# A change to a kernel

A Trainium2 kernel in Tile. Each change is traced through the code before it is run; then its result is given, and at the end why.

## The inputs

From the reference program:

~~~python
D_MODEL = 2048
BATCH = 1
SEQ = 512
DEPTH = 1
GRID_W = 64
CTX_LEN = 256
EPS = 1e-6
N_MOD = 6
RW_HEAD_DIM = 64
RW_WIDTH = D_MODEL // 2
RW_HEADS = RW_WIDTH // RW_HEAD_DIM
DECAY_LORA = 64
AAA_LORA = 64
GATE_LORA = 160
LNX_EPS = 64e-5
RW_STATE_COLS = 2 * RW_WIDTH + 2 * DECAY_LORA + 2 * AAA_LORA
RW_COLS = RW_STATE_COLS + RW_WIDTH + GATE_LORA
RET_WIDTH = D_MODEL - RW_WIDTH
RET_HEADS = 8
RET_HEAD_DIM = RET_WIDTH // RET_HEADS
RET_CHUNK = 128
ROPE_BASE = 10000.0
RET_STATE_COLS = 2 * RET_WIDTH
RET_COLS = 4 * RET_WIDTH
P_IN = RW_COLS + RET_COLS
D_MIX = RW_WIDTH + RET_WIDTH
D_FF = 5632
kernel_name = 'hybrid_rwkv7_retention_convglu_dit'
_first_inputs = setup_inputs
~~~

The reference program's inputs, by name, type and shape:

~~~text
x: float32 [1, 512, 2048]
c: float32 [1, 2048]
ctx: float32 [1, 256, 2048]
c_ctx: float32 [2048]
w_ada: float32 [1, 2048, 12288]
b_ada: float32 [1, 12288]
norm_pre_mix: float32 [1, 2048]
norm_post_mix: float32 [1, 2048]
norm_pre_ffn: float32 [1, 2048]
norm_post_ffn: float32 [1, 2048]
w_in: float32 [1, 2048, 7584]
rw_conv: float32 [1, 3, 3488]
rw_w0: float32 [1, 2, 1024]
rw_w_up: float32 [1, 2, 64, 1024]
rw_a0: float32 [1, 2, 1024]
rw_a_up: float32 [1, 2, 64, 1024]
rw_g_up: float32 [1, 160, 1024]
rw_k_k: float32 [1, 1024]
rw_k_a: float32 [1, 1024]
rw_r_k: float32 [1, 16, 64]
rw_lnx_w: float32 [1, 1024]
rw_lnx_b: float32 [1, 1024]
w_out: float32 [1, 2048, 2048]
ffn_w_gate: float32 [1, 2048, 5632]
ffn_w_up: float32 [1, 2048, 5632]
ffn_conv: float32 [1, 3, 3, 5632]
ffn_conv_b: float32 [1, 5632]
ffn_w_down: float32 [1, 5632, 2048]
~~~

## The kernel

This version passes the check below. Parts that the changes do not touch are left out, as marked.

~~~python
import math
from contextlib import ExitStack
from itertools import chain
import numpy as np
import concourse.bass as bass
from concourse import mybir
F32 = mybir.dt.float32
F32R = mybir.dt.float32r
AF = mybir.ActivationFunctionType
ALU = mybir.AluOpType
PSUM = bass.MemoryType.PSUM
DRAM = bass.MemoryType.DRAM
D = 2048
KT = D // 128
L = 512
LC = 256
NP = 8
NH = 8
NF = 44
NQ = 4
FQ = NF // NQ
CDEC = math.exp(-0.5)
T_WD, T_AD, T_K, T_V, T_R, T_G0, T_RK, T_RV, T_RQ, T_RG = 16, 17, 0, 8, 18, 26, 27, 35, 43, 51
PK_K, PK_A, PR_K, PLNW, PLNB, PW0, PA0, PNPRE, PNPOST, PFPRE, PFPOST, PCONV, PFCB, PFCW, PBADA = range(15)
PLEN = [NP, NP, NP, NP, NP, 2 * NP, 2 * NP, KT, KT, KT, KT, 28 * 3, NF, NF * 9, 96]
POFF = np.concatenate([[0], np.cumsum(PLEN)]).tolist()
NPAR = POFF[-1]
TILES = [0, 0, 5, 5, 7, 7, 7, 7, 6, 6, 4]
SRAW = 8
SW = 2
SPART = 9
SADA = 5
LOOK = 2
CTILES = 13
SPANS = [78.0, 90.0, 45.0]
Y = dict(p0=2, p1=1, d0=4, d1=1, d2=2, b=1, s0=0.8, s1=3, s2=2, s3=2, c0=1, c1=1, c2=1.5, c3=1.5, o0=1, o1=1, o2=4)
HEADS = [2, 2]
class Obj:
    pass
def flat(ap):
    return ap.rearrange("p s t -> p (s t)")
def pull(steps, n=None):
    while n is None or n > 0:
        if next(steps, True):
            return
        n = n and n - 1
def drain(steps):
    for _ in steps:
        pass
class Kernel:
    def __init__(self, tc, a, out):
        self.tc, self.nc, self.a, self.out = tc, tc.nc, a, out
        self.es = ExitStack()
    def pool(self, es, name, bufs=1, **kw):
        return es.enter_context(self.tc.tile_pool(name=name, bufs=bufs, **kw))
    def bank(self):
        return self.ps_rw.tile([128, 512], F32, name="bank")
    def gbank(self):
        return self.ps_g.tile([128, 512], F32, name="gbank")
    def obank(self):
        return self.ps_out.tile([128, 512], F32, name="obank")
    def cbank(self):
        return self.ps_c.tile([128, 512], F32, name="bank")
    def t2(self):
        return self.work.tile([128, 520], F32, name="t2", bufs=self.nt2)
    def o2(self):
        return self.work.tile([128, 512], F32, name="o2", bufs=2)
    def t4(self):
        return self.work.tile([128, 1024], F32, name="t4", bufs=2)
    def t1(self):
        return self.work.tile([128, 256], F32, name="t1", bufs=2)
    def sv(self):
        return self.work.tile([128, 2, 2, 128], F32, name="sv", bufs=3)
    def w(self):
        return self.work.tile([128, 256], F32, name="w", bufs=self.nw)
    def part(self, src, pool, bufs, rawp=None):
        nc, w = self.nc, SW if rawp else self.wk
        n, m = src.shape[1:]
        raw = (rawp or self.wp).tile([128, w, 128], F32, name="raw", bufs=SRAW if rawp else self.rbufs)
        nc.sync.dma_start(raw[:, 0:n, 0:m], src)
        hi = pool.tile([128, w, 128], F32R, name="whi", bufs=bufs)
        lo = pool.tile([128, w, 128], F32R, name="wlo", bufs=bufs)
        nc.scalar.copy(hi[:, 0:n, 0:m], raw[:, 0:n, 0:m])
        nc.vector.tensor_tensor(lo[:, 0:n, 0:m], raw[:, 0:n, 0:m], hi[:, 0:n, 0:m].bitcast(F32), op=ALU.subtract)
        return hi[:, :, 0:m], lo[:, :, 0:m]
    def weights(self, src, nk, pool=None):
        for k0 in range(0, nk, self.wk):
            n = min(self.wk, nk - k0)
            hi, lo = self.part(src[:, k0:k0 + n], pool or self.wp, self.wbufs)
            for k in range(n):
                yield k0 + k, hi[:, k], lo[:, k]
    def gemm(self, src, nk, xh, xl):
        m = src.shape[2]
        ps = self.gbank()
        n = xh(0).shape[1]
        o = ps[0:m, 0:n]
        for k, hi, lo in self.weights(src, nk):
            self.nc.tensor.matmul(o, hi, xh(k), start=(k == 0), stop=False)
            self.nc.tensor.matmul(o, hi, xl(k), start=False, stop=False)
            self.nc.tensor.matmul(o, lo, xh(k), start=False, stop=(k == nk - 1))
        return o
    def stream(self, srcs):
# ... lines 103 to 105 left out
        def load():
            src = next(blocks, None)
            if src is not None:
                n, m = src.shape[1:]
                raw = self.wp.tile([128, w, 128], F32, name="raw", bufs=self.rbufs)
                nc.sync.dma_start(raw[:, 0:n, 0:m], src)
                raws.append((raw, n, m))
        def cut():
            if raws:
                raw, n, m = raws.pop(0)
                hi = self.wp.tile([128, w, 128], F32R, name="whi", bufs=self.wbufs)
                lo = self.wp.tile([128, w, 128], F32R, name="wlo", bufs=self.wbufs)
                nc.scalar.copy(hi[:, 0:n, 0:m], raw[:, 0:n, 0:m])
                nc.vector.tensor_tensor(lo[:, 0:n, 0:m], raw[:, 0:n, 0:m], hi[:, 0:n, 0:m].bitcast(F32), op=ALU.subtract)
                parts.append((hi, lo, n, m))
                load()
        for _ in range(self.rbufs):
            load()
        for _ in range(self.wbufs - 1):
            cut()
        while parts:
            hi, lo, n, m = parts.pop(0)
            for k in range(n):
                if k == 1:
                    cut()
                yield hi[:, k, 0:m], lo[:, k, 0:m]
    def split(self, src, hi, lo, bias=None):
        nc = self.nc
        if bias is None:
            nc.scalar.copy(hi, src)
            nc.vector.tensor_tensor(lo, src, hi.bitcast(F32), op=ALU.subtract)
        else:
            nc.scalar.activation(hi, src, AF.Identity, bias=bias)
            nc.vector.scalar_tensor_tensor(lo, src, bias, hi.bitcast(F32), op0=ALU.add, op1=ALU.subtract)
    def par(self, i, n=None):
        return self.prm[:, POFF[i]:POFF[i + 1]]
    def run(self):
        with ExitStack() as es:
            self.cp = self.pool(es, "const")
            self.dr = self.pool(es, "dram", space=DRAM)
            with ExitStack() as esw, ExitStack() as es1, ExitStack() as esx:
# ... lines 147 to 152 left out
                self.lo = [[self.keep.tile([128, n], F32, name=f"{c}{n}") for c in ("tw", "ta")] for n in (LC, L)]
# ... lines 154 to 177 left out
    def mixers(self, es, esw, esx, whole):
# ... lines 179 to 185 left out
        self.wst = self.stream([self.win(t) for ts, _ in ctx + tiles for t in ts])
        steps = [lambda b=b: self.context(b) for b in range(nc_)] + [lambda p=p: self.latent(p) for p in range(NP)]
        for ts, f in ctx[:2]:
            drain(f())
        ctx = ctx[2:]
        esa, ada = ExitStack(), iter(())
        B = steps[0]()
        drain(self.rw_prep(B))
        for i, n in enumerate(TILES):
            last = i == len(TILES) - 1
            if i < 2:
                todo = (ctx[:CTILES], ctx[CTILES:])[i]
            else:
                todo, tiles = (tiles, []) if last else (tiles[:n], tiles[n:])
            n, gone, done = KT * sum(len(ts) for ts, _ in todo), 0, 0.0
            todo = chain.from_iterable(f() for _, f in todo)
            span = SPANS[0] if B.r is None else SPANS[2] if last else SPANS[1]
            nxt = None
            if last:
                work = self.rw_fill(B)
            else:
                nxt = steps[i + 1]()
                work = chain(self.rw_fill(B), self.rw_chain(B))
            for t in work:
                done += t
                while gone < n and gone + 1 <= done / span * n:
                    next(todo)
                    gone += 1
                    if gone % 5 == 0:
                        pull(ada, 1)
            if i == 1:
                drain(todo)
                gone = n
                esx.close()
                ap = self.pool(esa, "ada2", side="right", reuse_waits="tile")
                ada = chain(self.ada_rest(ap, 0, 1, 2), self.ada_rest(ap, 1, 1, 2))
            if not last:
                if i == nc_ - 1:
                    esc.close()
                    self.work, self.nt2 = self.pool(es, "work", reuse_waits="tile"), 8
                    self.nw = 3
                    bw = self.bw = self.pool(es, "batch0", reuse_waits="tile")
                old, B = B, nxt
                work = self.rw_prep(B)
                if old.r is not None:
                    work = chain(work, self.rw_out(old))
                for t in work:
                    done += t
                    while gone < n and gone + 1 <= done / span * n:
                        next(todo)
                        gone += 1
                        if gone % 5 == 0:
                            pull(ada, 1)
            drain(todo)
        pull(ada)
        esa.close()
        px = len(TILES) - 1 - nc_
        esw.close()
        with ExitStack() as es1:
            bws = [bw, self.pool(es1, "batch1", side="right", reuse_waits="tile")]
            self.rp = self.pool(es1, "ret", side="right", reuse_waits="tile")
            self.lp = self.rp
            self.rope, heads = None, 0
            left = NP - px
            for i in range(left):
                drain(self.rw_chain(B))
                old = B
                if i + 1 < left:
                    self.bw = bws[(i + 1) % 2]
                    B = self.latent(px + i + 1)
                    drain(self.rw_prep(B))
                    drain(self.rw_fill(B))
                drain(self.rw_out(old))
                for h in range(HEADS[i]):
                    self.retention(heads, 0)
                    heads += 1
        es.close()
        with ExitStack() as es1:
            self.ps_g = self.pool(es1, "ps_g3", bufs=4, space=PSUM)
            self.ps_rw = self.pool(es1, "ps_r3", bufs=4, space=PSUM)
            self.fp = self.pool(whole, "ffn_h", side="right", reuse_waits="tile")
            self.rope, self.rp = None, self.pool(es1, "ret2", reuse_waits="tile")
            self.oh = [self.fp.tile([128, L], F32R, name=f"hh{k}") for k in range(KT)]
            self.ol = [self.fp.tile([128, L], F32R, name=f"hl{k}") for k in range(KT)]
            for k in range(NP + heads):
                t = self.rp.tile([128, L], F32, name="om", bufs=4)
                self.nc.sync.dma_start(t, self.o_mix[k])
                self.split(t, self.oh[k], self.ol[k])
            for h in range(heads, NH):
                self.retention(h, 1)
    def const(self, name, pool=None, dtype=F32):
        src = self.a[name]
        t = (pool or self.cp).tile(list(src.shape), dtype, name="c_" + name)
        self.nc.sync.dma_start(t, src)
        return t
    def setup(self):
        nc = self.nc
        self.cc = self.const("cc")
        self.prm = self.const("prm")
        self.ident = self.const("ident")
        self.sel = self.const("sel")
        self.ones = self.cp.tile([128, 128], F32, name="ones")
        nc.vector.memset(self.ones, 1.0)
        self.eps = self.cp.tile([128, 1], F32, name="eps")
        nc.vector.memset(self.eps, 1e-6)
        self.sc = self.cp.tile([128, KT, 32], F32, name="sc")
        nc.vector.memset(self.sc, 0.0)
        nc.scalar.activation(self.sc[:, :, 0:2], self.cc, AF.Silu)
        self.s1 = self.cp.tile([128, KT, 2], F32, name="s1")
        self.sh1 = self.cp.tile([128, KT, 2], F32, name="sh1")
        self.mod = self.cp.tile([128, 4, KT], F32, name="mod")
        self.conv_w = self.par(PCONV).rearrange("p (t w) -> p t w", w=3)
        self.states = self.dr.tile([NP, 64, 2, 128], F32, name="states")
        self.kv_c = self.dr.tile([2, NP, 128, LC], F32, name="kv_c")
        self.kvr = self.dr.tile([3, NP, 128, L], F32, name="kvr")
        self.ret_s = self.dr.tile([NH, 128, 2, 128], F32, name="ret_s")
        self.ret_t = self.dr.tile([4, NH, 128, L], F32, name="ret_t")
        self.o_mix = self.dr.tile([KT, 128, L], F32, name="o_mix")
    def rw_setup(self):
        nc, P = self.nc, self.rcon
        self.ident2 = self.const("ident2", P)
        self.ones_blk = self.const("ones_blk", P)
        self.centre = self.const("centre", P)
        self.smask = self.const("smask", P)
        self.cmask = self.const("cmask", P)
        self.rdec = self.const("rdec", P)
        self.k_k, self.k_a, self.r_k = self.par(PK_K), self.par(PK_A), self.par(PR_K)
        self.lnx_w, self.lnx_b = self.par(PLNW), self.par(PLNB)
        self.kah = P.tile([128, NP], F32, name="kah")
        self.kam = P.tile([128, NP], F32, name="kam")
        self.w0h = P.tile([128, 2, NP], F32, name="w0h")
        self.a0h = P.tile([128, 2, NP], F32, name="a0h")
# ... lines 318 to 321 left out
        self.eps12 = P.tile([128, 1], F32, name="eps12")
        nc.vector.memset(self.eps12, 1e-12)
        self.epslnx = P.tile([128, 1], F32, name="epslnx")
        nc.vector.memset(self.epslnx, 64e-5)
        self.sg0 = P.tile([128, L], F32, name="sg0")
        t = P.tile([128, L], F32, name="sg1")
        self.sg1, self.v1 = t[0:32], t
    def ada_block(self, pool, src, tag="ada", bufs=3):
        nc = self.nc
        ps = self.bank()
        for k0 in range(0, KT, 4):
            w = pool.tile([128, 4, 256], F32, name=tag, bufs=bufs)
# ... lines 334 to 338 left out
        t = pool.tile([128, 256], F32, name=tag + "_t", bufs=2)
# ... lines 340 to 344 left out
    def rstd(self, pool, ss, n, width, name):
        nc = self.nc
        r = pool.tile([128, n], F32, name=name)
        nc.scalar.activation(r, ss, AF.Sqrt, scale=1.0 / width, bias=self.eps)
        nc.vector.reciprocal(r, r)
        return r
    def start(self):
        nc, a, sp = self.nc, self.a, self.sp
        xs, rs = [], []
        for pool, name, n, tag in ((self.xc, "ctxT", LC, "cl"), (self.xp, "xT", L, "xl")):
            ps = self.gbank()
            raw = []
            for k in range(KT):
                t = pool.tile([128, n], F32, name=f"{tag}r{k}", tag=f"{tag}{k}")
                nc.sync.dma_start(t, a[name][:, k])
                sq = sp.tile([128, L], F32, name="sq", bufs=2)[:, 0:n]
                nc.scalar.activation(sq, t, AF.Square)
                nc.tensor.matmul(ps[:, 0:n], self.ones, sq, start=(k == 0), stop=(k == KT - 1))
                raw.append(t)
            xs.append(raw)
            rs.append(self.rstd(sp, ps[:, 0:n], n, D, f"r{n}"))
        b = self.par(PBADA).rearrange("p (m k) -> p m k", m=6)
        npre = self.par(PNPRE)
        tiles = (T_WD, T_AD, T_K, T_V)
        pl = [self.gbank() for _ in range(3)] + [self.bank()]
        pc = [self.bank() for _ in range(2)]
        self.xh, self.xl, self.xch, self.xcl = [], [], [], []
        def mod(k):
            pt = self.ada_block(sp, a["ada1"][k], bufs=SADA)
            nc.vector.tensor_scalar(self.sh1[:, k], pt[:, 0:2], b[:, 0, k:k + 1], None, op0=ALU.add)
            t = sp.tile([128, 2], F32, name="sc1", bufs=2)
            nc.vector.tensor_scalar(t, pt[:, 2:4], b[:, 1, k:k + 1], 1.0, op0=ALU.add, op1=ALU.add)
            nc.vector.tensor_scalar(self.s1[:, k], t, npre[:, k:k + 1], None, op0=ALU.mult)
            for i, (pool, n, c, his, los) in enumerate(((self.xc, LC, "c", self.xch, self.xcl), (self.xp, L, "x", self.xh, self.xl))):
                y = sp.tile([128, L], F32, name="y", bufs=2)[:, 0:n]
                nc.vector.scalar_tensor_tensor(y, xs[i][k], self.s1[:, k, 1 - i:2 - i], rs[i], op0=ALU.mult, op1=ALU.mult)
                his.append(pool.tile([128, n], F32R, name=f"{c}h{k}"))
                los.append(pool.tile([128, n], F32R, name=f"{c}l{k}", tag=f"{c}l{k}"))
                self.split(y, his[k], los[k], bias=self.sh1[:, k, 1 - i:2 - i])
        for k in range(LOOK):
            mod(k)
        for k in range(KT):
            if k % SW == 0:
                ws = [self.part(a["w_in"][tile][:, k:k + SW], sp, SPART, sp) for tile in tiles]
            if k + LOOK < KT:
                mod(k + LOOK)
            for i in range(len(tiles)):
                hi, lo = (w[:, k % SW] for w in ws[i])
                for o, xh, xl, first, last in ((pl[i], self.xh[k], self.xl[k], True, True),
                                               (pc[i // 2][:, LC * (i % 2):LC * (i % 2) + LC], self.xch[k], self.xcl[k], i % 2 == 0, i % 2 == 1)):
                    nc.tensor.matmul(o, hi, xh, start=(first and k == 0), stop=False)
                    nc.tensor.matmul(o, hi, xl, start=False, stop=False)
                    nc.tensor.matmul(o, lo, xh, start=False, stop=(last and k == KT - 1))
        for ctx in (True, False):
            for i in range(2):
                self.lora(ctx, i, pc[0][:, LC * i:LC * i + LC] if ctx else pl[i])
            for i in range(2):
                self.rw_store(ctx, i, 0, pc[1][:, LC * i:LC * i + LC] if ctx else pl[2 + i])
    def proj(self, ctx):
        xh, xl = (self.xch, self.xcl) if ctx else (self.xh, self.xl)
        ps = self.gbank()
        for k in range(KT):
            hi, lo = next(self.wst)
            o = ps[0:hi.shape[1], 0:xh[0].shape[1]]
            self.nc.tensor.matmul(o, hi, xh[k], start=(k == 0), stop=False)
            self.nc.tensor.matmul(o, hi, xl[k], start=False, stop=False)
            self.nc.tensor.matmul(o, lo, xh[k], start=False, stop=(k == KT - 1))
            if k < KT - 1:
                yield
        return o
    def win(self, tile):
        return self.a["w_g1"] if tile is None else self.a["w_in"][tile]
    def conv3(self, ps, out, ci):
        nc = self.nc
        m, n = out.shape
        w = self.conv_w[0:m, ci]
        nc.scalar.activation(out, ps, AF.Copy, scale=w[:, 1:2])
        nc.vector.scalar_tensor_tensor(out[:, 1:n], ps[:, 0:n - 1], w[:, 0:1], out[:, 1:n], op0=ALU.mult, op1=ALU.add)
        nc.vector.scalar_tensor_tensor(out[:, 0:n - 1], ps[:, 1:n], w[:, 2:3], out[:, 0:n - 1], op0=ALU.mult, op1=ALU.add)
    def ev(self):
        return self.wp.tile([128, L], F32, name="ev", bufs=2)
    def lora(self, ctx, i, ps):
        nc = self.nc
        n = LC if ctx else L
        dst = self.lo[0 if ctx else 1][i]
        if i == 1:
            self.conv3(ps, dst, T_AD)
        else:
            t = self.ev()[:, 0:n]
            self.conv3(ps, t, T_WD)
            nc.scalar.activation(dst, t, AF.Tanh)
    def rw_store(self, ctx, i, p, ps):
        t = self.ev()[:, 0:(LC if ctx else L)]
        self.conv3(ps, t, (T_K, T_V, T_R)[i] + p)
        self.nc.sync.dma_start(self.kv_c[i, p] if ctx else self.kvr[i, p], t)
    def rw_load(self, ctx, i, groups):
        t = self.work.tile([128, 8, 64], F32, name="kvr"[i])
        for s0, n, p in groups:
            self.nc.sync.dma_start(flat(t[:, s0:s0 + n]), self.kv_c[i, p] if ctx else self.kvr[i, p])
        return t
    def context(self, b):
        B = Obj()
        B.groups = [(0, 4, 2 * b), (4, 4, 2 * b + 1)]
        B.r, B.first, B.own = None, True, True
        B.tw = lambda d, s0, n: self.lo[0][0][64 * d:64 * d + 64]
        B.ta = lambda d, s0, n: self.lo[0][1][64 * d:64 * d + 64]
        return B
    def latent_tiles(self):
        def rw(p, i):
            return ((T_K, T_V, T_R)[i] + p,), lambda: self.rw_proj(False, i, p)
        tiles = [rw(0, 2)] + [((t,), lambda i=i: self.latent_gate(i)) for i, t in enumerate((T_G0, None))]
        tiles += [rw(p, i) for p in range(1, NP) for i in range(3)]
        return tiles + [(((T_RK, T_RV, T_RQ, T_RG)[i] + h,), lambda h=h, i=i: self.latent_ret(h, i)) for h in range(NH) for i in range(4)]
    def context_tiles(self):
        tiles = [((T_K, T_V)[i] + p,) for p in range(1, NP) for i in range(2)]
        tiles = [(t, lambda t=t: self.rw_proj(True, t[0] // NP, t[0] % NP)) for t in tiles]
        return tiles + [((T_RK + h, T_RV + h), lambda h=h: self.ret_context(h)) for h in range(NH)]
    def rw_proj(self, ctx, i, p):
        ps = yield from self.proj(ctx)
        self.rw_store(ctx, i, p, ps)
        yield
    def latent_ret(self, h, i):
        nc = self.nc
        ps = yield from self.proj(False)
        t = self.ev()
        nc.scalar.activation(t, ps, AF.Silu if i == 3 else AF.Copy)
        nc.sync.dma_start(self.ret_t[i, h], t)
        yield
    def latent_gate(self, i):
        nc = self.nc
        m, ci, dst = ((128, T_G0, self.sg0), (32, 27, self.sg1))[i]
        ps = yield from self.proj(False)
        t = self.ev()[0:m]
        self.conv3(ps, t, ci)
        nc.scalar.activation(dst, t, AF.Sigmoid)
        yield
    def latent(self, p):
        B = Obj()
        B.groups = [(0, 8, p)]
        B.own = p % 2 == 0 or self.lp is None
        B.first = False
        B.r = True
        B.tw = lambda d, s0, n: self.lo[1][0][64 * d:64 * d + 64]
        B.ta = lambda d, s0, n: self.lo[1][1][64 * d:64 * d + 64]
        return B
    def ret_context(self, h):
# ... lines 491 to 500 left out
        for c in range(2):
            nc.tensor.transpose(pt[:, c * 128:(c + 1) * 128], k[:, c * 128:(c + 1) * 128], self.ident)
            nc.tensor.transpose(pt[:, (2 + c) * 128:(3 + c) * 128], v[:, c * 128:(c + 1) * 128], self.ident)
        vt = self.ev()[:, 0:256]
        nc.scalar.copy(vt, pt[:, 256:512])
        kt = self.ev()
        for c in range(2):
            for d in range(2):
                nc.vector.tensor_scalar(kt[:, (2 * d + c) * 128:(2 * d + c + 1) * 128], pt[:, c * 128:(c + 1) * 128],
                                        self.rdec[:, h, 2 * d + c:2 * d + c + 1], None, op0=ALU.mult)
        ps = self.obank()
        for d in range(2):
            for c in range(2):
                nc.tensor.matmul(ps[:, d * 128:(d + 1) * 128], kt[:, (2 * d + c) * 128:(2 * d + c + 1) * 128], vt[:, c * 128:(c + 1) * 128],
                                 start=(c == 0), stop=(c == 1))
        s = self.ev()[:, 0:256]
        nc.scalar.copy(s, ps[:, 0:256])
        nc.sync.dma_start(self.ret_s[h].rearrange("p d e -> p (d e)"), s)
    def retention(self, h, wide):
        nc, a, rp = self.nc, self.a, self.rp
        if self.rope is None:
            self.rope = rp.tile([128, 2, L], F32, name="rope")
            nc.sync.dma_start(self.rope, a["rope"])
        def tile(name, n=L, bufs=1 + wide):
            return rp.tile([128, n], F32, name=name, bufs=bufs)
        def ld(i, name, bufs=2):
            t = tile(name, bufs=bufs)
            nc.sync.dma_start(t, self.ret_t[i, h])
            return t
        rot = []
        for i in (2, 0):
            x = ld(i, "rx", 2 + 2 * wide)
            xs = tile("rxs", bufs=2 + 2 * wide)
            for b in range(4):
                o = 32 * (b ^ 1)
                nc.sync.dma_start(xs[32 * b:32 * b + 32], self.ret_t[i, h][o:o + 32])
            y = tile("rot", bufs=2 + 2 * wide)
            nc.vector.tensor_tensor(y, x, self.rope[:, 0], op=ALU.mult)
            t = tile("rtmp")
            nc.gpsimd.tensor_tensor(t, xs, self.rope[:, 1], op=ALU.mult)
            nc.vector.tensor_tensor(y, y, t, op=ALU.add)
            rot.append(y)
        q, k = rot
        v, g = ld(1, "rv"), ld(3, "rg")
        dec = tile("dec", 896, 2)
        nc.sync.dma_start(dec, a["rtab"][h])
        gam = tile("gam")
        nc.sync.dma_start(gam, a["rgam"][h:h + 1].broadcast_to([128, L]))
        st = tile("rst", 256).rearrange("p (d e) -> p d e", d=2)
        nc.sync.dma_start(st, self.ret_s[h])
        pv = self.gbank()
        for c in range(4):
            nc.tensor.transpose(pv[:, c * 128:(c + 1) * 128], v[:, c * 128:(c + 1) * 128], self.ident)
        vt = tile("rvt").rearrange("p (c e) -> p c e", c=4)
        nc.scalar.copy(flat(vt), pv)
        py = self.gbank()
        for c in range(4):
            ps = self.bank()
            nc.tensor.matmul(ps, k[:, c * 128:(c + 1) * 128], q, start=True, stop=True)
            t = tile("prob", bufs=2 + 2 * wide)
            nc.vector.tensor_tensor(t, ps, dec[:, 384 - 128 * c:896 - 128 * c], op=ALU.mult)
            nc.tensor.matmul(py, vt[:, c], t, start=(c == 0), stop=False)
        for d in range(2):
            qd = tile("qd")
            nc.gpsimd.tensor_tensor(qd, q, gam if d == 0 else gam[:, ::-1], op=ALU.mult)
            nc.tensor.matmul(py, st[:, d], qd, start=False, stop=(d == 1))
        sq = tile("rsq" if wide else "rtmp")
        nc.scalar.activation(sq, py, AF.Square)
        pn = self.gbank()
        nc.tensor.matmul(pn, self.ones, sq, start=True, stop=True)
        sd = tile("rsd" if wide else "rx", bufs=2)
        nc.scalar.activation(sd, pn, AF.Sqrt, scale=1.0 / 128, bias=self.eps)
        nc.vector.reciprocal(sd, sd)
        o = tile("ro" if wide else "rxs", bufs=2)
        nc.vector.tensor_tensor(o, py, sd, op=ALU.mult)
        nc.vector.tensor_tensor(o, o, g, op=ALU.mult)
        if wide:
            self.split(o, self.oh[NP + h], self.ol[NP + h])
        else:
            nc.sync.dma_start(self.o_mix[NP + h], o)
    def ada_rest(self, pool, m, nk=2, bufs=3):
        nc = self.nc
        b = self.par(PBADA).rearrange("p (m k) -> p m k", m=6)
        for j in range(KT // 4):
            acc = pool.tile([128, 512], F32, name="adacc", bufs=nk)
            for k0 in range(0, KT, nk):
                w = pool.tile([128, nk, 512], F32, name="adaw", bufs=bufs)
                nc.sync.dma_start(w, self.a["ada2"][m, j, :, k0:k0 + nk])
                for k in range(nk):
                    c = self.sc[:, k0 + k, 0:1]
                    if k0 + k == 0:
                        nc.vector.tensor_scalar(acc, w[:, k], c, None, op0=ALU.mult)
                    else:
                        nc.vector.scalar_tensor_tensor(acc, w[:, k], c, acc, op0=ALU.mult, op1=ALU.add)
                yield False
            ps = self.bank()
            for q in range(4):
                nc.tensor.matmul(ps[:, q:q + 1], acc[:, 128 * q:128 * q + 128], self.ones[:, 0:1], start=True, stop=True)
            nc.vector.tensor_tensor(self.mod[:, m, 4 * j:4 * j + 4], ps[:, 0:4], b[:, 2 + m, 4 * j:4 * j + 4], op=ALU.add)
        o = self.mod[:, m]
        if m == 2:
            nc.vector.scalar_tensor_tensor(o, o, 1.0, self.par(PFPRE), op0=ALU.add, op1=ALU.mult)
        elif m != 1:
            nc.vector.tensor_tensor(o, o, self.par(PNPOST if m == 0 else PFPOST), op=ALU.mult)
    def mix_out(self):
        nc, a, mp = self.nc, self.a, self.mp
        oh, ol = self.oh, self.ol
        acc = mp.tile([128, L], F32, name="acc")
        ys = []
        ada = self.ada_rest(mp, 2)
        for c in range(KT):
            ps = self.gemm(a["w_out"][c], KT, lambda k: oh[k], lambda k: ol[k])
            sq = self.square(mp, ps)
            y = mp.tile([128, L], F32, name=f"y{c}")
            nc.scalar.activation(y, ps, AF.Copy, scale=self.mod[:, 0, c:c + 1])
            if c == 0:
                nc.gpsimd.tensor_copy(acc, sq)
            elif c < KT - 1:
                nc.vector.tensor_tensor(acc, acc, sq, op=ALU.add)
            ys.append(y)
            pull(ada, 3)
        pull(ada)
        ps = self.bank()
        nc.tensor.matmul(ps, self.ones, acc, start=True, stop=False)
        nc.tensor.matmul(ps, self.ones, sq, start=False, stop=True)
        r = self.rstd(mp, ps, L, D, "r1")
        self.x1 = self.dr.tile([KT, 128, L], F32, name="x1")
        ps = self.bank()
        for c in range(KT):
            x = mp.tile([128, L], F32, name="xin", bufs=12) if c < 12 else mp.tile([128, L], F32, name="ht", bufs=3) if c < 14 else mp.tile([128, L], F32, name="sqs", bufs=3)
            nc.sync.dma_start(x, a["xT"][:, c])
            self.scale_add(ys[c], r, x, c)
            nc.sync.dma_start(self.x1[c], ys[c])
            nc.tensor.matmul(ps, self.ones, self.square(mp, ys[c]), start=(c == 0), stop=(c == KT - 1))
        r = self.rstd(mp, ps, L, D, "r2")
        self.hh = [self.fp.tile([128, L], F32R, name=f"hh{k}") for k in range(KT)]
        self.hl = [self.fp.tile([128, L], F32R, name=f"hl{k}") for k in range(KT)]
        first = [(self.gbank(), self.weights(src, KT, pool)) for src, pool in ((a["w_gate"][0], self.wp), (a["w_up_ffn"][0], mp))]
        self.first = [ps for ps, _ in first]
        for c in range(KT):
            t = mp.tile([128, L], F32, name="ht", bufs=3)
            nc.vector.scalar_tensor_tensor(t, ys[c], self.mod[:, 2, c:c + 1], r, op0=ALU.mult, op1=ALU.mult)
            self.split(t, self.hh[c], self.hl[c], bias=self.mod[:, 1, c:c + 1])
            for ps, ws in first:
                k, hi, lo = next(ws)
                nc.tensor.matmul(ps, hi, self.hh[c], start=(c == 0), stop=False)
                nc.tensor.matmul(ps, hi, self.hl[c], start=False, stop=False)
                nc.tensor.matmul(ps, lo, self.hh[c], start=False, stop=(c == KT - 1))
    def square(self, pool, src):
        sq = pool.tile([128, L], F32, name="sqs", bufs=3)
        self.nc.scalar.activation(sq, src, AF.Square)
        return sq
    def scale_add(self, y, r, x, c):
        self.nc.vector.tensor_tensor(y, y, r, op=ALU.mult)
        (self.nc.gpsimd if c % 2 else self.nc.vector).tensor_tensor(y, y, x, op=ALU.add)
    def ffn(self):
        nc, a, qp = self.nc, self.a, self.qp
# ... lines 658 to 660 left out
        for i in range(2):
            gpad = qp.tile([128, 10, 66], F32, name=f"grid{i}")
            nc.gpsimd.memset(gpad, 0.0)
            grids.append(gpad)
        yacc = [qp.tile([128, L], F32, name=f"yf{c}") for c in range(KT)]
        xh, xl = (lambda k: self.hh[k]), (lambda k: self.hl[k])
        ss = qp.tile([128, L], F32, name="ss")
        ada = self.ada_rest(qp, 3, 1, 2)
        for q in range(NQ):
            dh = [qp.tile([128, L], F32R, name=f"dh{j}") for j in range(FQ)]
            dl = [qp.tile([128, L], F32R, name=f"dl{j}") for j in range(FQ)]
            for j in range(FQ):
# ... lines 673 to 676 left out
                acc = qp.tile([128, 8, 64], F32, name="cacc", bufs=2)
                nc.scalar.activation(acc, pg.rearrange("p (r c) -> p r c", c=64), AF.Identity, scale=cw[:, f, 4:5], bias=cb[:, f:f + 1])
                for i in (0, 1, 2, 3, 5, 6, 7, 8):
                    dy, dx = divmod(i, 3)
                    nc.vector.scalar_tensor_tensor(acc, grid[:, dy:dy + 8, dx:dx + 64], cw[:, f, i:i + 1], acc, op0=ALU.mult, op1=ALU.add)
                s = qp.tile([128, L], F32, name="sil", bufs=2)
                nc.scalar.activation(s, flat(acc), AF.Silu)
                pu = self.gemm(a["w_up_ffn"][f], KT, xh, xl) if f else self.first[1]
                hid = qp.tile([128, L], F32, name="hid", bufs=2)
# ... lines 686 to 691 left out
            for c in range(KT):
                ps = self.gemm(a["w_down"][q, c], FQ, lambda k: dh[k], lambda k: dl[k])
                if q == 0:
                    nc.scalar.copy(yacc[c], ps)
                else:
                    nc.vector.tensor_tensor(yacc[c], ps, yacc[c], op=ALU.add)
                if q == NQ - 1:
                    sq = self.square(qp, yacc[c])
                    nc.scalar.activation(yacc[c], yacc[c], AF.Copy, scale=self.mod[:, 3, c:c + 1])
                    if c == 0:
                        nc.gpsimd.tensor_copy(ss, sq)
                    elif c < KT - 1:
                        nc.vector.tensor_tensor(ss, ss, sq, op=ALU.add)
        ps = self.bank()
        nc.tensor.matmul(ps, self.ones, ss, start=True, stop=False)
        nc.tensor.matmul(ps, self.ones, sq, start=False, stop=True)
        r = self.rstd(qp, ps, L, D, "r3")
        for c in range(KT):
            x = self.fp.tile([128, L], F32, name=f"hh{c}")
# ... lines 711 to 713 left out
    def rw_prep(self, B):
        nc, work = self.nc, self.work
        ctx = B.r is None
        B.k, B.v = (self.rw_load(ctx, i, B.groups) for i in range(2))
        if not ctx:
            B.r = self.rw_load(ctx, 2, B.groups)
        B.up = {}
        for s0, n, p in B.groups:
            B.up[p] = work.tile([128, 2, 128], F32, name="up", bufs=2)
            nc.sync.dma_start(B.up[p], self.a["ups"][p, :, 0:2])
        sq = self.t2()
        for s0, n, p in B.groups:
            nc.scalar.activation(sq[:, s0 * 64:(s0 + n) * 64], flat(B.k[:, s0:s0 + n]), AF.Square, scale=self.k_k[:, p:p + 1])
        ps = self.bank()
        yield Y["p0"]
        nc.tensor.matmul(ps, self.ones_blk, sq[:, 0:512], start=True, stop=True)
        n1 = self.t2()
        nc.scalar.activation(n1[:, 0:512], ps, AF.Sqrt, bias=self.eps12)
        n2 = self.t2()
        nc.vector.reciprocal(n2[:, 0:512], n1[:, 0:512])
        B.kkn = work.tile([128, 8, 64], F32, name="kkn")
        for s0, n, p in B.groups:
            nc.vector.scalar_tensor_tensor(flat(B.kkn[:, s0:s0 + n]), flat(B.k[:, s0:s0 + n]),
                                           self.k_k[:, p:p + 1], n2[:, s0 * 64:(s0 + n) * 64], op0=ALU.mult, op1=ALU.mult)
        B.sw, B.sa = [], []
        for d in range(2):
            pz = self.bank()
            for s0, n, p in B.groups:
                nc.tensor.matmul(pz[:, s0 * 64:(s0 + n) * 64], B.up[p][64 * d:64 * d + 64, 0], B.tw(d, s0, n),
                                 start=True, stop=True)
            s = self.t2()
            sv3 = s.rearrange("p (s t) -> p s t", t=65)
            z = 0 if d == 0 else 64
            nc.gpsimd.memset(sv3[:, :, z:z + 1], 0.0)
            sv = sv3[:, :, 1 - d:65 - d]
            for s0, n, p in B.groups:
                nc.scalar.activation(sv[:, s0:s0 + n], pz[:, s0 * 64:(s0 + n) * 64].rearrange("p (s t) -> p s t", t=64),
                                     AF.Tanh, bias=self.w0h[:, d, p:p + 1], scale=0.5)
            nc.vector.tensor_scalar(sv, sv, 1.0, None, op0=ALU.add)
            B.sw.append(s)
            yield Y["p1"]
            pz = self.bank()
            for s0, n, p in B.groups:
                nc.tensor.matmul(pz[:, s0 * 64:(s0 + n) * 64], B.up[p][64 * d:64 * d + 64, 1], B.ta(d, s0, n),
                                 start=True, stop=True)
            a = self.t2()
            for s0, n, p in B.groups:
                nc.scalar.activation(a[:, s0 * 64:(s0 + n) * 64], pz[:, s0 * 64:(s0 + n) * 64], AF.Tanh, bias=self.a0h[:, d, p:p + 1], scale=0.5)
            B.sa.append(a)
            yield Y["p1"]
    def rw_fill(self, B):
        nc, work = self.nc, self.work
        ctx = B.r is None
        B.rt = self.bw.tile([128, 2, 8, 128], F32, name="rt")
        B.vt = B.rt[0:64, 0] if ctx else self.bw.tile([128, 8, 128], F32, name="vt")[64:128]
        pv = self.bank()
        for j in range(4):
            nc.tensor.transpose(pv[:, j * 128:(j + 1) * 128], flat(B.v[:, 2 * j:2 * j + 2]), self.ident)
        pvv = pv.rearrange("p (j c) -> p j c", c=128)
        nc.vector.tensor_copy(B.vt[:, 1::2], pvv[64:128])
        nc.scalar.copy(B.vt[:, 0::2], pvv[0:64])
        B.xa, B.bkt = [], []
        B.nt = work.tile([128, 16, 64], F32, name="nt") if B.own else self.lp.tile([128, 16, 64], F32, name="nt1")
        B.lc = self.bw.tile([64, 8, 2, 2], F32, name="lc")
        B.kd = None
        for d in range(2):
            yield from self.rw_dir(B, d)
        if not ctx:
            yield from self.rw_bonus(B)
        yield from self.rw_solve(B)
    def rw_bonus(self, B):
        nc, p = self.nc, B.groups[0][2]
        bt = B.kd[:, 0:512]
        nc.vector.scalar_tensor_tensor(bt, bt, self.r_k[:, p:p + 1], flat(B.r), op0=ALU.mult, op1=ALU.mult)
        yield Y["b"]
        pb = self.bank()
        nc.tensor.matmul(pb, self.ones_blk, bt, start=True, stop=True)
        nc.vector.tensor_tensor(bt, pb, flat(B.v), op=ALU.mult)
    def rw_dir(self, B, d):
        nc, work = self.nc, self.work
        ctx = B.r is None
        c = self.t2()
        s = B.sw[d]
# ... lines 797 to 800 left out
        lam, ilam = self.t2(), self.t2()
        nc.scalar.activation(lam, c, AF.Exp, scale=-CDEC / 2)
        nc.scalar.activation(ilam, c, AF.Exp, scale=CDEC / 2)
        lv, iv = lam.rearrange("p (s t) -> p s t", t=65), ilam.rearrange("p (s t) -> p s t", t=65)
        linc, lprev = lv[:, :, 1 - d:65 - d], lv[:, :, d:64 + d]
        iinc = iv[:, :, 1 - d:65 - d]
        lend = lv[:, :, 64] if d == 0 else lv[:, :, 0]
        for s0, n, p in B.groups:
            o = B.lc[:, s0:s0 + n, d] if d == 0 else B.lc[:, s0:s0 + n, d][:, ::-1]
            for h in range(2):
                nc.gpsimd.tensor_copy(o[:, :, h], lend[64 * h:64 * h + 64, s0:s0 + n])
        a = B.sa[d]
        u = self.t2()
        for s0, n, p in B.groups:
            sl = slice(s0 * 64, (s0 + n) * 64)
            nc.scalar.activation(u[:, sl], a[:, sl], AF.Identity, scale=self.kah[:, p:p + 1], bias=self.kam[:, p:p + 1])
        kd = self.lp.tile([128, 512], F32, name="kd", bufs=2) if self.lp and d == 0 else self.t2()
        kdv = kd[:, 0:512].rearrange("p (s t) -> p s t", t=64)
        nc.vector.tensor_tensor(kd[:, 0:512], u[:, 0:512], flat(B.k), op=ALU.mult)
        if not ctx:
            if d == 0:
                B.kd = kd
            else:
                nc.gpsimd.tensor_tensor(B.kd[:, 0:512], B.kd[:, 0:512], kd[:, 0:512], op=ALU.add)
        bk = (self.lp or self.work).tile([128, 1024], F32, name="bk" if self.lp else "t4", bufs=1 if self.lp else 2).rearrange("p (s c) -> p s c", c=128)
        nc.vector.tensor_tensor(bk[:, :, 64:128], kdv, iinc, op=ALU.mult)
# ... lines 827 to 829 left out
        W = 64 if ctx else 128
        xa = self.bw.tile([128, 8, 2, W], F32, name=f"xa{d}")
        B.xa.append(xa)
        own = xa[:, :, 0]
        nc.vector.tensor_tensor(own[:, :, 0:64], B.kkn, lprev, op=ALU.mult)
        if not ctx:
            nc.vector.tensor_tensor(own[:, :, 64:128], B.r, linc, op=ALU.mult)
        bkt = self.bw.tile([128, 8, 128], F32, name=f"bkt{d}")
        B.bkt.append(bkt)
        for q in range(2):
            yield Y["d0"] if q == 0 else Y["d1"]
            pt = self.bank()
            for j in range(4):
                nc.tensor.transpose(pt[:, j * 128:(j + 1) * 128], bk[:, 4 * q + j], self.ident)
            nc.scalar.copy(flat(bkt[:, 4 * q:4 * q + 4]), pt)
        nc.vector.tensor_copy(xa[0:64, :, 1], xa[64:128, :, 0])
# ... lines 846 to 881 left out
        B.tt = B.rt.rearrange("p d s (h c) -> p d (s h) c", h=2)
# ... lines 883 to 907 left out
    def rw_chain(self, B):
        nc, work = self.nc, self.work
        ctx = B.r is None
        if not ctx:
            B.yb = work.tile([128, 8, 128], F32, name="yb")
        cur = {}
        def load(st, slots, first):
            sv = self.sv()
            for d in range(2):
                nc.gpsimd.tensor_copy(sv[64:128, :, d], B.vt[:, slots[d]][:, None, :].broadcast_to([64, 2, 128]))
            return sv
# ... lines 919 to 979 left out
    def rw_out(self, B):
        nc = self.nc
        p = B.groups[0][2]
        bank = self.obank
        up = self.work.tile([128, 2, 128], F32, name="upg")
        nc.sync.dma_start(up, self.a["ups"][p, :, 2:4])
        py = bank()
        for c in range(8):
            nc.tensor.matmul(py[:, c * 64:(c + 1) * 64], B.yb[:, c], self.ident2, start=True, stop=True)
        y = self.o2()
        nc.scalar.copy(y, py)
        yield Y["o0"]
        pc = bank()
        nc.tensor.matmul(pc, self.centre, y, start=True, stop=True)
        sd = self.o2()
        nc.scalar.activation(sd, pc, AF.Square)
        nc.scalar.copy(y, pc)
        yield Y["o1"]
        pvar = bank()
        nc.tensor.matmul(pvar, self.ones_blk, sd, start=True, stop=True)
        nc.scalar.activation(sd, pvar, AF.Sqrt, scale=1.0 / 64, bias=self.epslnx)
        nc.vector.reciprocal(sd, sd)
        nc.vector.scalar_tensor_tensor(y, y, self.lnx_w[:, p:p + 1], sd, op0=ALU.mult, op1=ALU.mult)
        nc.vector.scalar_tensor_tensor(y, y, self.lnx_b[:, p:p + 1], B.kd[:, 0:512], op0=ALU.add, op1=ALU.add)
        yield Y["o2"]
        pg = bank()
        nc.tensor.matmul(pg, up[:, 0], self.sg0, start=True, stop=False)
        nc.tensor.matmul(pg, up[0:32, 1], self.sg1, start=False, stop=True)
        nc.vector.tensor_tensor(y, y, pg, op=ALU.mult)
        nc.sync.dma_start(self.o_mix[p], y)
def _constants():
# ... lines 1011 to 1026 left out
    for d, (s, t) in enumerate(((i[:, None], i[None]), (i[None], i[:, None]))):
        cm[:, d, 0:64] = np.tile(s < t, (2, 1))
        cm[:, d, 64:] = np.tile(s <= t, (2, 1))
# ... lines 1030 to 1052 left out
    def cols(w):
        k, n = w.shape
        return np.ascontiguousarray(w.reshape(k // 128, 128, n // 128, 128).transpose(2, 1, 0, 3))
    def vec(v):
        return v.reshape(-1, 128).T
# ... lines 1058 to 1086 left out
def kernel(**inputs):
# ... lines 1088 to 1093 left out
    aps = {k: nc.dram_tensor(k, v.shape, mybir.dt.from_np(v.dtype), kind="ExternalInput").ap() for k, v in arrays.items()}
    out = nc.dram_tensor("out", (128, KT, L), F32, kind="ExternalOutput").ap()
# ... lines 1096 to 1100 left out
~~~

## The check

Each version is built for the chip and then run in the instruction-level simulator with its race detector on. The run must end, and the outputs must be finite and agree with the reference within bounds. A version can fail by a data race, a semaphore race, a deadlock, NaN or inf, wrong values, a read of memory that it has not written, or a refusal by the build. The simulator fills memory that was never written with NaN and refuses most reads of bytes that still belong to an earlier tile. Tile gives a tile its slot at its first write; tiles of one tag take their slots in the order in which the code first writes them, while other ready work may be reordered; a deadlock over slots is found when the kernel is built.

## Change 1, to the kernel above

~~~diff
--- before.py
+++ after.py
@@ -32,7 +32,8 @@
 SADA = 5
 LOOK = 2
 CTILES = 13
-SPANS = [78.0, 90.0, 45.0]
+SPANS = [78.0, 90.0, 45.0, 45.0, 70.0, 14.0]
+LAG = 8
 Y = dict(p0=2, p1=1, d0=4, d1=1, d2=2, b=1, s0=0.8, s1=3, s2=2, s3=2, c0=1, c1=1, c2=1.5, c3=1.5, o0=1, o1=1, o2=4)
 HEADS = [2, 2]
 class Obj:
@@ -47,6 +48,16 @@
 def drain(steps):
     for _ in steps:
         pass
+def merge(streams):
+    at = [0.0] * len(streams)
+    left = list(range(len(streams)))
+    while left:
+        i = min(left, key=lambda j: at[j])
+        t = next(streams[i][0], None)
+        if t is None:
+            left.remove(i)
+        else:
+            at[i] += t / streams[i][1]
 class Kernel:
     def __init__(self, tc, a, out):
         self.tc, self.nc, self.a, self.out = tc, tc.nc, a, out
@@ -248,17 +259,16 @@
             self.rope, heads = None, 0
             left = NP - px
             for i in range(left):
-                drain(self.rw_chain(B))
                 old = B
+                streams = [(chain(self.rw_chain(old), self.rw_out(old)), SPANS[3])]
                 if i + 1 < left:
                     self.bw = bws[(i + 1) % 2]
                     B = self.latent(px + i + 1)
-                    drain(self.rw_prep(B))
-                    drain(self.rw_fill(B))
-                drain(self.rw_out(old))
-                for h in range(HEADS[i]):
-                    self.retention(heads, 0)
-                    heads += 1
+                    streams.append((chain(self.rw_prep(B), self.rw_fill(B)), SPANS[4]))
+                if HEADS[i]:
+                    streams.append((chain.from_iterable(self.retention(heads + h, 0) for h in range(HEADS[i])), SPANS[5] * HEADS[i]))
+                    heads += HEADS[i]
+                merge(streams)
         es.close()
         with ExitStack() as es1:
             self.ps_g = self.pool(es1, "ps_g3", bufs=4, space=PSUM)
@@ -271,8 +281,8 @@
                 t = self.rp.tile([128, L], F32, name="om", bufs=4)
                 self.nc.sync.dma_start(t, self.o_mix[k])
                 self.split(t, self.oh[k], self.ol[k])
-            for h in range(heads, NH):
-                self.retention(h, 1)
+            todo = [self.retention(h, 1) for h in range(heads, NH)]
+            merge([(chain.from_iterable(todo[0::2]), 1), (chain([LAG], chain.from_iterable(todo[1::2])), 1)])
     def const(self, name, pool=None, dtype=F32):
         src = self.a[name]
         t = (pool or self.cp).tile(list(src.shape), dtype, name="c_" + name)
@@ -541,6 +551,7 @@
             nc.vector.tensor_tensor(y, y, t, op=ALU.add)
             rot.append(y)
         q, k = rot
+        yield 2
         v, g = ld(1, "rv"), ld(3, "rg")
         dec = tile("dec", 896, 2)
         nc.sync.dma_start(dec, a["rtab"][h])
@@ -553,31 +564,48 @@
             nc.tensor.transpose(pv[:, c * 128:(c + 1) * 128], v[:, c * 128:(c + 1) * 128], self.ident)
         vt = tile("rvt").rearrange("p (c e) -> p c e", c=4)
         nc.scalar.copy(flat(vt), pv)
-        py = self.gbank()
-        for c in range(4):
+        qd = []
+        for d in range(2):
+            qd.append(tile("qd" if wide else "rxs", bufs=2))
+            nc.gpsimd.tensor_tensor(qd[d], q, gam if d == 0 else gam[:, ::-1], op=ALU.mult)
+        yield 1
+        def score(c):
             ps = self.bank()
             nc.tensor.matmul(ps, k[:, c * 128:(c + 1) * 128], q, start=True, stop=True)
             t = tile("prob", bufs=2 + 2 * wide)
             nc.vector.tensor_tensor(t, ps, dec[:, 384 - 128 * c:896 - 128 * c], op=ALU.mult)
-            nc.tensor.matmul(py, vt[:, c], t, start=(c == 0), stop=False)
+            return t
+        py = self.gbank()
+        t = score(0)
+        yield 1
+        for c in range(4):
+            nx = score(c + 1) if c < 3 else None
+            yield 1
+            for n in range(4):
+                nc.tensor.matmul(py[:, n * 128:(n + 1) * 128], t[:, n * 128:(n + 1) * 128], vt[:, c], start=(c == 0 and n == 0), stop=False)
+            t = nx
         for d in range(2):
-            qd = tile("qd")
-            nc.gpsimd.tensor_tensor(qd, q, gam if d == 0 else gam[:, ::-1], op=ALU.mult)
-            nc.tensor.matmul(py, st[:, d], qd, start=False, stop=(d == 1))
-        sq = tile("rsq" if wide else "rtmp")
-        nc.scalar.activation(sq, py, AF.Square)
-        pn = self.gbank()
-        nc.tensor.matmul(pn, self.ones, sq, start=True, stop=True)
-        sd = tile("rsd" if wide else "rx", bufs=2)
-        nc.scalar.activation(sd, pn, AF.Sqrt, scale=1.0 / 128, bias=self.eps)
-        nc.vector.reciprocal(sd, sd)
-        o = tile("ro" if wide else "rxs", bufs=2)
-        nc.vector.tensor_tensor(o, py, sd, op=ALU.mult)
-        nc.vector.tensor_tensor(o, o, g, op=ALU.mult)
+            for n in range(4):
+                nc.tensor.matmul(py[:, n * 128:(n + 1) * 128], qd[d][:, n * 128:(n + 1) * 128], st[:, d], start=False, stop=(d == 1 and n == 3))
+        y = tile("ry" if wide else "rtmp").rearrange("p (n e) -> p n e", n=4)
+        ss = tile("rss", 4, 2)
+        for n in range(4):
+            nc.scalar.activation(y[:, n], py[:, n * 128:(n + 1) * 128], AF.Square, accum_out=ss[:, n:n + 1])
+        nc.scalar.activation(ss, ss, AF.Sqrt, scale=1.0 / 128, bias=self.eps)
+        nc.vector.reciprocal(ss, ss)
+        for n in range(4):
+            nc.scalar.activation(y[:, n], py[:, n * 128:(n + 1) * 128], AF.Copy, scale=ss[:, n:n + 1])
+        yield 3
+        po = self.gbank()
+        for n in range(4):
+            nc.tensor.transpose(po[:, n * 128:(n + 1) * 128], y[:, n], self.ident)
+        o = tile("ro", bufs=2) if wide else g
+        nc.vector.tensor_tensor(o, po, g, op=ALU.mult)
         if wide:
             self.split(o, self.oh[NP + h], self.ol[NP + h])
         else:
             nc.sync.dma_start(self.o_mix[NP + h], o)
+        yield 1
     def ada_rest(self, pool, m, nk=2, bufs=3):
         nc = self.nc
         b = self.par(PBADA).rearrange("p (m k) -> p m k", m=6)
~~~

### Trace

1. The hunks, in order.
 - Constants: `SPANS` grows to six entries, and `LAG = 8` is new.
 - `merge` is new. It advances the stream whose scaled clock `at[j]` is lowest.
 - `mixers`, two-batch tail: `rw_chain(old)`+`rw_out(old)`, `rw_prep(B)`+`rw_fill(B)` and the retention heads become three merged streams. It touches pools work, `bws`, `lp`/`rp`, the PSUM pools and DRAM `o_mix`.
 - `mixers`, last part: heads `heads..7` go in two merged streams, the second behind `LAG`.
 - `retention`: it becomes a generator. `qd` is written early, under tag `rxs` when narrow. `py` turns into [time, channel] in four 128-column blocks. The norm uses `accum_out` into the new tag `rss`, then scales into `y` (`ry`/`rtmp`). Four transposes go to `po`, and the narrow output lands in `g`.

2. Does `merge` end and keep clocks sane? `next(streams[i][0], None)` returns None only at exhaustion. Every yield in the printed generators is a number, and the old loops already did `done += t` on the rw ones. `SPANS[3]`, `SPANS[4]` and `SPANS[5] * 2` are 45, 70 and 28, none zero. `chain([LAG], ...)` yields 8 once. It terminates.

3. Matmul orientation. `t` is [s, t] for key block c, and `vt[:, c]` is [s, e]. With lhsT `t[:, n*128:(n+1)*128]` and rhs `vt[:, c]`, the output is [t_n, e]. `qd[d][:, block n]` is [channel, t_n] and `st[:, d]` is [channel, e], so that output is [t_n, e] too. Shapes are 128x128 and the contraction is over 128 partitions. The sums equal the old ones, transposed.

4. Do four blocks in one bank lose their accumulation? The only `start` is at c=0, n=0. The Trainium skill's PSUM page says that the first matmul clears the written-bits of the whole 2 KiB bank on the quadrants it writes, and that later matmuls without the flag overwrite where the bit is clear and add where it is set. So n=1,2,3 at c=0 overwrite their own columns. At c=1, n=0 adds, and so on up to c=3 and d=0,1. No second start hits this bank. The columns are disjoint, so this is sound.

5. The norm. `activation(y[:, n], py block, AF.Square, accum_out=ss[:, n:n+1])` sums 128 channels per time row in fp32. All four columns of `ss` are written before Sqrt reads `ss`. The scale 1/128 and `self.eps` match the old ones matmul. `AF.Copy` with a [128,1] scale then rewrites `y`. The transpose turns [t_n, e] into [e, t_n] in `po`, and the DVE multiply has one PSUM input and one SBUF input. Operands are legal. Both PSUM writers here are TensorE, and in the changed lines GpSimd touches only `q`, `gam` and `qd` in SBUF.

6. Narrow slots. `rxs` has 2 buffers. The two `xs` tiles are released by their gpsimd multiplies, then `qd[0]` and `qd[1]` take the slots and hold them to the final matmuls. The next head's `xs` waits on those matmuls, which need nothing from that head. `rtmp` has 1 buffer: the second rotation product is consumed by the add, then `y` takes the slot. `prob` has 2: `score(c+1)` holds the second while `t` is live, and block c releases its slot before `score(c+2)`. `rg` has 2, and its release follows the DMA out. No cycle shows here.

7. Wide slots. Stream A runs 2,3,4,5,6,7,8 while B stands at 8. The tie goes to A, which issues its qd matmuls and goes to 11. B then starts head 5, reaches 10, and writes its `qd` pair at 10 to 11. A starts head 6 at 12 and writes `qd` at 14 to 15, while B's pair is live with only `bufs=2`. Is that a cycle? B's matmuls need B's `prob`, `py`, `vt` and `st`. `prob` has 4 slots against two live per stream, and head 6's own `prob` tiles drain through its `py` without `qd`. B can finish and release the pair, so this is a delay only. `ps_g3` with 4 and `ps_r3` with 4 hold at most two live gbanks per stream and the score banks.

8. Overlap of `rw_chain(old)` with `rw_prep`/`rw_fill(B)`. `self.bw` is switched before the merge, and the printed `rw_fill` reads it lazily, so batch 7 lands in `batch1` while batch 6 sits in `batch0`. `nt` and `nt1` are separate because `B.own` is false for p=7. The bodies of `rw_chain` and `rw_solve` are left out, so how they share `w`, `t1` and the banks when interleaved cannot be decided here.

9. Which heads does the merged retention stream compute? The line is
 `chain.from_iterable(self.retention(heads + h, 0) for h in range(HEADS[i]))`,
 followed by `heads += HEADS[i]`, then `merge(streams)`. A Python generator expression evaluates only its outermost iterable, `range(HEADS[i])`, at creation. The element `self.retention(heads + h, 0)` is evaluated when the item is pulled, and `heads` is a closure variable of `mixers`. Nothing pulls an item before `merge`.
 - i=0: `heads` is 0 at creation and becomes 2. `merge` then pulls `retention(2, 0)` and `retention(3, 0)`.
 - i=1: `heads` becomes 4 before the pull, giving `retention(4, 0)` and `retention(5, 0)`.
 Here `left` is 2: `TILES` has 11 entries and context batches pair the 8 head pairs, so `nc_` should be 4 and px 6; its definition is left out, but `HEADS` has two entries, which agrees.

10. Who reads the missing heads? In the last part, `for k in range(NP + heads)` runs k=0..11 and does `dma_start(t, self.o_mix[k])`. `o_mix[0..7]` come from `rw_out(p)`. `o_mix[8 + h]` is written only by narrow `retention(h, 0)`, now for h=2,3,4,5, that is indices 10..13. Indices 8 and 9 have no writer in any printed line, and they are read at k=8 and k=9. The wide list is `[self.retention(h, 1) for h in range(heads, NH)]`, a list evaluated at once with `heads` = 4, so it covers 4..7 and never 0 or 1. Can the build catch it? `o_mix` is one DRAM tile with other slices written, so it has a first write, and no printed line would refuse the read.

11. What the read brings: `o_mix` is a `dr` DRAM tile holding never-written bytes at 8 and 9, which the simulator fills with NaN. The DMA copies them into `om`, and `split` carries them into `oh[8]`, `ol[8]`, `oh[9]` and `ol[9]`. `mix_out` would then contract over all KT tiles, so NaN would reach every output unless the unwritten read is reported sooner.

12. Weighing. The late binding of `heads` is certain on every schedule. The interleaving of the unseen chain and solve bodies is only a possible deadlock. The orientation, written-bits and slot questions closed. The forecast is a failure whose first event is the DMA of `o_mix[8]`, memory no instruction has written. NaN downstream is the same fault seen later and is the nearest alternative label.

Verdict before the run: it reads memory that it has not written, or goes out of bounds (chance of passing: 4 in 100).

### Result

The version produced NaN or inf.

~~~text
NonfiniteError: o_mix_92 has 65536 nan elements, 100%
~~~

## Trying a fix

Steps 9 to 11 found it. The 65536 nan elements are 128 x 512, one whole slice of `o_mix`, which fits `o_mix[8]` from step 10. The repair must fix `heads + h` before `heads += HEADS[i]`, so that heads 0 to 3 get written; a list binds it where the streams are built.

~~~diff
--- before.py
+++ after.py
@@ -267,5 +267,5 @@
                     streams.append((chain(self.rw_prep(B), self.rw_fill(B)), SPANS[4]))
                 if HEADS[i]:
-                    streams.append((chain.from_iterable(self.retention(heads + h, 0) for h in range(HEADS[i])), SPANS[5] * HEADS[i]))
+                    streams.append((chain.from_iterable([self.retention(heads + h, 0) for h in range(HEADS[i])]), SPANS[5] * HEADS[i]))
                     heads += HEADS[i]
                 merge(streams)
~~~

The list calls `retention` with 0 and 1, then 2 and 3, while the bodies still run only inside `merge`. `o_mix[8]` to `o_mix[11]` are then all written before the reads. Tile counts, tags and order stay those of the version that already built, so space and slots bring little new risk. What remains is a wrong value or race in the new norm or the overlapped chain that the NaN hid. Chance of passing: 91 in 100.

The patched version passed the check.

The pass bears out the binding fault and the forecast that no wrong value or race was left behind it; it does not show which slice the message counted, and the patched version was not run on a chip. The patch cures the fault and gives up no overlap: the bodies still run inside `merge`. Moving `heads += HEADS[i]` below `merge(streams)` would also mend it, by the code.

## Why change 1 failed

The deciding rule is Python's: a generator expression evaluates its outermost iterable at once and its element at each pull, when a closure variable may have moved. It is seen in the code; the NaN fill is the checker's. The kernel before the change was protected by calling `self.retention(heads, 0)` before `heads += 1`.

A chip would be harmed too: `split` would take whatever DRAM held in the unwritten slices as two heads' outputs (not run).

The trace in hindsight. The cause was right, and step 9 decided it; steps 10 and 11 led to the unwritten slices and their NaN. The verdict's label missed: the checker reported NaN, which step 12 had kept only as the nearest alternative. It reported it in `o_mix` itself and not downstream; the message does not say whether the slice was the `o_mix[8]` that step 12 named. The failing version was built and simulated, so Tile found no slot deadlock while building it; that settles the deadlock question of step 7 and the slot part of step 8, where the `rw_chain` and `rw_solve` bodies are left out. Step 2 claimed too much: not every yield in the printed generators is a number, since `proj`, `rw_proj`, `latent_ret` and `latent_gate` contain a bare `yield`, which gives None. Those generators do not enter `merge`, so the fault lies elsewhere, but `merge` would drop a stream that yielded None as if it were exhausted. Step 9's `nc_` rested on a left-out line, backed by the two entries of `HEADS`. The layout and written-bits reasoning of steps 3 to 5 is supported by the patched version, which keeps those lines and passed.

To carry over. When immediate calls become generators merged later, check whether each argument is bound at creation or at first pull, and whether a variable such as `heads` changes in between. Then list which indices are written and compare them with those that the next phase reads.
